# A change to a kernel

A Trainium2 kernel in Tile for eight cores. Each change is traced through the code before it is run; then its result is given, and at the end why.

## The inputs

From the reference program:

~~~python
D_MODEL = 2048
BATCH = 1
SEQ = 256
DEPTH = 4
GRID_W = 64
CTX_LEN = 256
N_MIXERS = 3
EPS = 1e-6
F_GROUPS = 4
M_HEADS = 8
M_DQK = D_MODEL // (2 * M_HEADS)
M_DV = D_MODEL // M_HEADS
M_QK = M_HEADS * M_DQK
M_V = M_HEADS * M_DV
M_CHUNK = 64
M_IN = 2 * M_QK + 3 * M_V + 4 * M_HEADS
A_HEADS = 16
A_KV = 4
A_HD = 128
A_GROUP = A_HEADS // A_KV
A_Q = A_HEADS * A_HD
A_KVW = A_KV * A_HD
A_IN = 2 * A_Q + 2 * A_KVW
A_BLOCK = 128
A_ROT_AXIS = A_HD // 2
ROPE_THETA = 10000.0
N_FNET = (DEPTH + 2) // 3
N_MLSTM = (DEPTH + 1) // 3
N_ATTN = DEPTH // 3
kernel_name = 'hybrid_fnet_mlstm_gqa_prefix_dit'
_drawn_inputs = setup_float32
def setup_float32(seed: int = 0) -> dict:
    key = jax.random.key(0)
    ks = jax.random.split(key, 20)
    D = D_MODEL
    nrm = lambda k, shape, s: jax.random.normal(k, shape, jnp.float32) * s
    f_bias = jnp.linspace(3.0, 6.0, M_HEADS, dtype=jnp.float32)
    base = jnp.stack([jnp.zeros_like(f_bias), f_bias, jnp.zeros_like(f_bias), f_bias])
    b_gate = (base[None] + nrm(ks[11], (N_MLSTM, 4, M_HEADS), 0.1)).reshape(N_MLSTM, 4 * M_HEADS)
    return {
        'x': nrm(ks[0], (BATCH, SEQ, D), 1.0),
        'c': nrm(ks[1], (BATCH, D), 1.0),
        'ctx': nrm(ks[2], (BATCH, CTX_LEN, D), 1.0),
        'c_ctx': nrm(ks[3], (D,), 1.0),
        'ada_w': nrm(ks[4], (DEPTH, D, 3 * D), 0.5 * D ** -0.5),
        'ada_b': nrm(ks[5], (DEPTH, 3 * D), 0.01),
        'norm_g': 1.0 + nrm(ks[6], (DEPTH, D), 0.02),
        'fnet_w_gate': nrm(ks[7], (N_FNET, D, D), D ** -0.5),
        'fnet_w_out': nrm(ks[8], (N_FNET, D, D), D ** -0.5),
        'mlstm_w_in': nrm(ks[9], (N_MLSTM, D, M_IN), D ** -0.5),
        'mlstm_b_gate': b_gate,
        'mlstm_hn': 1.0 + nrm(ks[12], (N_MLSTM, M_V), 0.02),
        'mlstm_w_out': nrm(ks[13], (N_MLSTM, M_V, D), M_V ** -0.5),
        'attn_w_in': nrm(ks[14], (N_ATTN, D, A_IN), D ** -0.5),
        'attn_qn': 1.0 + nrm(ks[15], (N_ATTN, A_HD), 0.02),
        'attn_kn': 1.0 + nrm(ks[16], (N_ATTN, A_HD), 0.02),
        'attn_w_out': nrm(ks[17], (N_ATTN, A_Q, D), A_Q ** -0.5),
        'final_g': 1.0 + nrm(ks[18], (D,), 0.02),
    }
def setup_float32(seed=0):
    import zlib
    import numpy as np
    out = dict(_drawn_inputs(seed))
    spreads = {}
    factors = {'ada_b': 3.548,
     'norm_g': 4.366,
     'mlstm_hn': 8.0,
     'attn_qn': 8.0,
     'attn_kn': 8.0,
     'final_g': 2.84}
    for name, (base, spread) in spreads.items():
        noise = np.random.default_rng([zlib.crc32(name.encode()), seed]).standard_normal(out[name].shape)
        drawn = base * np.exp(spread * noise) if base else spread * noise
        out[name] = __import__('jax').numpy.asarray(drawn.astype(out[name].dtype))
    for name, factor in factors.items():
        out[name] = (out[name] * factor).astype(out[name].dtype)
    return out
def setup_inputs():
    return {k: jnp.asarray(v).astype(jnp.bfloat16) for k, v in setup_float32(0).items()}
~~~

## The kernel

This version passes the check below. Parts that the changes do not touch are left out, as marked.

~~~python
import numpy as np
import concourse.bass as bass
from concourse import mybir
F32 = mybir.dt.float32
F16 = mybir.dt.float16
BF16 = mybir.dt.bfloat16
AF = mybir.ActivationFunctionType
OP = mybir.AluOpType
AX = mybir.AxisListType
D = 2048
KT = 16
P = 128
T = 256
GROUPS = [list(range(8))]
EPS = 1e-6
MID_SCALE = 1.0 / 64.0
def input_shard_spec():
    cols = ("core_a", "core_b", "hbm")
    return {
        "x": (None, None, cols),
        "ctx": (None, None, cols),
        "norm_g": (None, cols),
        "fnet_w_gate": (None, None, cols),
        "fnet_w_out": (None, None, cols),
        "mlstm_hn": (None, cols),
        "mlstm_w_out": (None, None, cols),
        "attn_w_out": (None, None, cols),
    }
def _hi_lo(a):
    hi = a.astype(np.float16)
    lo = (a - hi.astype(np.float64)).astype(np.float16)
    return hi, lo
def _constants(nc):
    c = {}
    c["ident32"] = nc.inline_tensor(np.eye(P, dtype=np.float32), name="c_ident32")
# ... lines 36 to 39 left out
    for par in range(2):
        sl = slice(256 * par, 256 * par + 256)
        halves.append(np.concatenate([np.cos(ang)[:, sl], np.sin(ang)[:, sl]], axis=1))
    td = np.stack(halves)
    hi, lo = _hi_lo(td)
    c["td_hi"] = nc.inline_tensor(hi, name="c_td_hi")
    c["td_lo"] = nc.inline_tensor(lo, name="c_td_lo")
    t = np.arange(256)
    angt = 2 * np.pi * ((t[:, None] * t[None, :]) % 256) / 256
    tt = np.concatenate([np.cos(angt), -np.sin(angt)], axis=1)
    hi, lo = _hi_lo(tt)
    c["tt_hi"] = nc.inline_tensor(hi, name="c_tt_hi")
    c["tt_lo"] = nc.inline_tensor(lo, name="c_tt_lo")
# ... lines 53 to 62 left out
    c["cos"] = nc.inline_tensor(np.cos(ra).astype(np.float32), name="c_cos")
    c["sin"] = nc.inline_tensor(np.sin(ra).astype(np.float32), name="c_sin")
    c["onehot"] = nc.inline_tensor(np.eye(8, dtype=np.float32), name="c_onehot")
    return c
def kernel(tc, ins, outs):
    nc = tc.nc
    cst = _constants(nc)
    pid = nc.sync.partition_id()
# ... lines 71 to 85 left out
    ):
        def psA(shape=(P, 512), dt=F32):
            return pa.tile(list(shape), dt, name="psA", tag="A")
        def psB(shape=(P, 512), dt=F32):
            return pb.tile(list(shape), dt, name="psB", tag="B")
        def psC(shape=(P, 512), dt=F32):
            return pc.tile(list(shape), dt, name="psC", tag="C")
        def load(pool, shape, dt, src, name, eng=None, tag=None):
            t = pool.tile(list(shape), dt, name=name, **({"tag": tag} if tag else {}))
            (eng or nc.sync).dma_start(out=t[:], in_=src)
            return t
        mm = nc.tensor.matmul
        ident32 = load(cp, [P, P], F32, cst["ident32"][:, :], "ident32", nc.scalar)
        ident16 = load(cp, [P, P], F16, cst["ident16"][:, :], "ident16", nc.scalar)
        ccol = cp.tile([P, 2, KT], BF16, name="ccol")
        nc.scalar.dma_start(out=ccol[:, 0, :], in_=ins["c"][0].rearrange("(p k) -> p k", p=P))
        nc.scalar.dma_start(out=ccol[:, 1, :], in_=ins["c_ctx"].rearrange("(p k) -> p k", p=P))
        xin = {}
        for s, nm in (("C", "ctx"), ("L", "x")):
            xin[s] = load(kp, [P, 2, 256], BF16, ins[nm][0].rearrange("(b p) f -> p b f", p=P), "xin" + s, tag="xin" + s)
        prow = cp.tile([16, 256], BF16, name="prow")
# ... lines 107 to 113 left out
        def load_ada(i, j):
            t = ap_.tile([P, KT, 256], BF16, name=f"ada{i}{j}", tag="ada")
            nc.sync.dma_start(
                out=t[:],
                in_=ins["ada_w"][i].rearrange("(p k) c -> p k c", k=KT)[:, :, bass.ds(pid * 256 + j * D, 256)],
            )
            ada_chunks[i, j] = t
        def load_w(src, n, name, tag=None, eng=None):
            return load(wp, [P, KT, n], BF16, src, name, eng, tag)
        kview = lambda a: a.rearrange("(k p) c -> p k c", p=P)
        load_ada(0, 1)
        load_ada(0, 0)
        wg0 = load_w(kview(ins["fnet_w_gate"][0]), 256, "wg0", tag="wg")
        td_hi = load(cp, [P, 4, 512], F16, cst["td_hi"][bass.ds(pid % 2, 1), :, :].rearrange("o (k p) c -> p (o k) c", p=P), "td_hi")
        td_lo = load(cp, [P, 4, 512], F16, cst["td_lo"][bass.ds(pid % 2, 1), :, :].rearrange("o (k p) c -> p (o k) c", p=P), "td_lo", tag="td_lo")
        tt_hi = load(cp, [P, 2, 512], F16, cst["tt_hi"].rearrange("(k p) c -> p k c", p=P), "tt_hi")
        tt_lo = load(cp, [P, 2, 512], F16, cst["tt_lo"].rearrange("(k p) c -> p k c", p=P), "tt_lo")
        load_ada(0, 2)
        wo0 = load_w(kview(ins["fnet_w_out"][0]), 256, "wo0", tag="wo")
        ones32 = cp.tile([P, P], F32, name="ones32")
        nc.vector.memset(ones32[:], 1.0)
        mhalf = cp.tile([P, 8], F32, name="mhalf")
        nc.gpsimd.memset(mhalf[:], -0.5)
        ident16b = cp.tile([P, P], BF16, name="ident16b")
        nc.vector.tensor_copy(out=ident16b[:], in_=ident16[:])
        pcol = cp.tile([P, 2, 16], F32, name="pcol")
# ... lines 140 to 143 left out
        fgcol = cp.tile([P, 2], F32, name="fgcol")
# ... lines 145 to 148 left out
        sc = cp.tile([P, KT, 4], F16, name="sc")
        th = cp.tile([P, 2, KT], F32, name="cth")
        sc32 = cp.tile([P, 2, KT], F32, name="sc32")
# ... lines 152 to 157 left out
        SI = {"L": 0, "C": 1}
        adav = {}
        def ada(i, j):
            w = ada_chunks[i, j]
            ps = psC()
            for m in range(2):
                for k in range(KT):
                    mm(ps[:, m * 4:m * 4 + 4], w[:, k, m * 128:(m + 1) * 128], sc[:, k, :], start=(k == 0), stop=(k == KT - 1))
            v = cp.tile([P, 2, 2], F32, name=f"adav{i}{j}")
            lo = sp.tile([P, 2, 2], F32, name="adalo")
            pv = ps[:, 0:8].rearrange("p (m h s) -> p m h s", m=2, h=2)
            nc.vector.tensor_copy(out=lo[:], in_=pv[:, :, 1, :])
            nc.vector.tensor_tensor(out=v[:], in0=pv[:, :, 0, :], in1=lo[:], op=OP.add)
            for m in range(2):
                nc.vector.tensor_scalar(out=v[:, m, :], in0=v[:, m, :], scalar1=pcol[:, m, i * 3 + j:i * 3 + j + 1], scalar2=(1.0 if j == 1 else 0.0), op0=OP.add, op1=OP.add)
                if j == 1:
                    nc.vector.tensor_scalar(out=v[:, m, :], in0=v[:, m, :], scalar1=pcol[:, m, 12 + i:13 + i], scalar2=None, op0=OP.mult)
            adav[i, j] = v
        xT = {}
        for s in "CL":
            xT[s] = kp.tile([P, 2, T], F32, name="xT" + s)
# ... lines 179 to 182 left out
            nc.vector.tensor_copy(out=xT[s][:], in_=pt[:])
        def gather(pairs, stream):
            with tc.collective(replica_groups=GROUPS, shared_outs=[o[:] for o, _ in pairs], sems=len(pairs), stream=stream) as cc:
                incs = []
                for (o, a), sem in zip(pairs, cc.sems):
                    incs.append(cc.remote_dma_broadcast_einops(o[:], a[:], remote_sem=sem, repeat="R p f -> S p R f"))
                for (o, a), sem, n in zip(pairs, cc.sems, incs):
                    cc.wait_inc(sem, n, acquire=[o[:]])
        def row_rstd(s):
            sq = f2.tile([P, 2, T], F32, name="sq", tag="F")
            nc.scalar.activation(out=sq[:], in_=xT[s][:], func=AF.Square)
            ps = psC()
            for b in range(2):
                for m in range(2):
                    mm(ps[:, b:b + 1], sq[:, m, b * 128:(b + 1) * 128], ones32[:, 0:1], start=(m == 0), stop=(m == 1))
            st = sp.tile([P, 2], F32, name="st" + s)
            nc.vector.tensor_copy(out=st[:], in_=ps[:, 0:2])
            sts = sp.tile([P, 8, 2], F32, name="sts" + s)
            gather([(sts, st)], s)
            ms = sp.tile([P, 2], F32, name="ms" + s)
            nc.vector.tensor_reduce(out=ms[:], in_=sts[:].rearrange("p r b -> p b r"), axis=AX.X, op=OP.add)
            nc.vector.tensor_scalar(out=ms[:], in0=ms[:], scalar1=1.0 / D, scalar2=EPS, op0=OP.mult, op1=OP.add)
            rs = sp.tile([P, 2], F32, name="rs" + s)
            nc.gpsimd.tensor_tensor(out=rs[:], in0=ms[:], in1=mhalf[:, 0:2], op=OP.pow)
            dg = s1.tile([P, 2, P], F32, name="dg" + s)
            for b in range(2):
                nc.vector.tensor_scalar(out=dg[:, b, :], in0=ident32[:], scalar1=rs[:, b:b + 1], scalar2=None, op0=OP.mult)
            pr = psB()
            mm(pr[:, 0:256], ones32[:], dg[:].rearrange("p b t -> p (b t)"), start=True, stop=True)
            return pr
        def bcast2(ap, n):
            return ap.rearrange("p (o t) -> p o t", o=1).broadcast_to([P, n, 256])
        def make_h(i, s, lo):
            pr = row_rstd(s)
            t = f2.tile([P, 2, T], F32, name="ht", tag="F")
            nc.vector.tensor_tensor(out=t[:], in0=xT[s][:], in1=bcast2(pr[:, 0:256], 2), op=OP.mult)
            hi = s1.tile([P, 512], F16, name="hi" + s)
            si = SI[s]
            a, b = adav[i, 1], adav[i, 0]
            if not lo:
                for m in range(2):
                    nc.vector.tensor_scalar(out=hi[:, m * 256:(m + 1) * 256], in0=t[:, m, :], scalar1=a[:, m, si:si + 1], scalar2=b[:, m, si:si + 1], op0=OP.mult, op1=OP.add)
                H = evp.tile([P, 8, 512], F16, name="Hh" + s)
                gather([(H, hi)], s)
                return H, None
            for m in range(2):
                nc.vector.tensor_scalar(out=t[:, m, :], in0=t[:, m, :], scalar1=a[:, m, si:si + 1], scalar2=b[:, m, si:si + 1], op0=OP.mult, op1=OP.add)
            return split_gather(t, s, "H")
        def split_gather(t, s, nm):
            hi = s1.tile([P, 512], F16, name="hi" + s)
            lw = s1.tile([P, 512], F16, name="lw" + s)
            tf = t[:].rearrange("p m t -> p (m t)")
            nc.scalar.activation(out=hi[:], in_=tf, func=AF.Copy)
            nc.vector.tensor_tensor(out=lw[:], in0=tf, in1=hi[:], op=OP.subtract)
            H = evp.tile([P, 8, 512], F16, name=nm + "h" + s, tag="Hh" + s)
            L = evp.tile([P, 8, 512], F16, name=nm + "l" + s, tag="Hl" + s)
            gather([(H, hi), (L, lw)], s)
            return H, L
        def kslice(H, k, a=0, n=256):
            o = (k % 2) * 256 + a
            return H[:, k // 2, o:o + n]
        def proj_T(w, c0, H, L, ps_ap):
            parts = [H] if L is None else [H, L]
            n = len(parts) * KT
            q = 0
            for h in parts:
                for k in range(KT):
                    mm(ps_ap, w[:, k, c0:c0 + 128], kslice(h, k), start=(q == 0), stop=(q == n - 1))
                    q += 1
        def silu2(ps_ap, name):
            th = f2.tile([P, 512], F32, name="zth", tag="F")
            nc.scalar.activation(out=th[:], in_=ps_ap, func=AF.Tanh, scale=0.5)
            z = f2.tile([P, 512], F32, name=name, tag="F")
            nc.vector.scalar_tensor_tensor(out=z[:], in0=th[:], scalar=1.0, in1=ps_ap, op0=OP.add, op1=OP.mult)
            return z
        def residual(i, s, w, H, L, gscale):
            g = adav[i, 2]
            si = SI[s]
            gs = sp.tile([P, 2], F32, name="gs" + s)
            nc.vector.tensor_scalar(out=gs[:], in0=g[:, :, si], scalar1=gscale, scalar2=None, op0=OP.mult)
            ps = psA()
            for m in range(2):
                proj_T(w, m * 128, H, L, ps[:, m * 256:(m + 1) * 256])
            for m in range(2):
                nc.vector.scalar_tensor_tensor(out=xT[s][:, m, :], in0=ps[:, m * 256:(m + 1) * 256], scalar=gs[:, m:m + 1], in1=xT[s][:, m, :], op0=OP.mult, op1=OP.add)
        grp = (pid_v // 2) * 2
        RS512 = float(1.0 / np.sqrt(512.0))
        def fnet_mid(s, H, L, wg):
            both = L is not None
            hg = s1.tile([P, 2, 512], F16, name="hg", tag="hg")
            nc.vector.tensor_copy(out=hg[:], in_=H[:, bass.ds(grp, 2), :])
            srcs = [hg]
            if both:
                lg = s1.tile([P, 2, 512], F16, name="lg", tag="lg")
                nc.vector.tensor_copy(out=lg[:], in_=L[:, bass.ds(grp, 2), :])
            psz = psA()
            for m in range(2):
                proj_T(wg, m * 128, H, L, psz[:, m * 256:(m + 1) * 256])
            zz = silu2(psz[:], "zz" + s)
            passes = [(hg, td_hi)] + ([(lg, td_hi), (hg, td_lo)] if both else [])
            ph, pl = [], []
            for b in range(2):
                ps = psA()
                n = len(passes) * 4
                q = 0
                for hsrc, tab in passes:
                    for k in range(4):
                        mm(ps[:], kslice(hsrc, k, b * 128, 128), tab[:, k, :], start=(q == 0), stop=(q == n - 1))
                        q += 1
                h = sp.tile([P, 512], F16, name=f"ph{b}", tag=f"q{b}")
                nc.scalar.activation(out=h[:], in_=ps[:], func=AF.Copy, scale=RS512)
                ph.append(h)
                if both:
                    l = sp.tile([P, 512], F16, name=f"pl{b}", tag=f"q{2 + b}")
                    nc.vector.scalar_tensor_tensor(out=l[:], in0=ps[:], scalar=RS512, in1=h[:], op0=OP.mult, op1=OP.subtract)
                    pl.append(l)
            passes = [(ph, tt_hi)] + ([(pl, tt_hi), (ph, tt_lo)] if both else [])
            psy = psA()
            for m in range(2):
                n = len(passes) * 4
                q = 0
                for src, tab in passes:
                    for b in range(2):
                        for cs in range(2):
                            mm(psy[:, m * 256:(m + 1) * 256], src[b][:, cs * 256 + m * 128:cs * 256 + m * 128 + 128], tab[:, b, cs * 256:cs * 256 + 256], start=(q == 0), stop=(q == n - 1))
                            q += 1
            c0 = 0.5 / 16.0 * MID_SCALE
            if both:
                t = f2.tile([P, 2, T], F32, name="ht", tag="F")
                nc.vector.scalar_tensor_tensor(out=t[:].rearrange("p m t -> p (m t)"), in0=psy[:], scalar=c0, in1=zz[:], op0=OP.mult, op1=OP.mult)
                return split_gather(t, s, "M")
            hi = s1.tile([P, 512], F16, name="hi" + s)
            nc.vector.scalar_tensor_tensor(out=hi[:], in0=psy[:], scalar=c0, in1=zz[:], op0=OP.mult, op1=OP.mult)
            M = evp.tile([P, 8, 512], F16, name="Mh" + s, tag="Hh" + s)
            gather([(M, hi)], s)
            return M, None
        ada(0, 1)
        ada(0, 0)
        HH = {s: make_h(0, s, True) for s in "CL"}
        load_ada(1, 1)
        load_ada(1, 0)
        mw = ins["mlstm_w_in"][0].rearrange("(k p) c -> p k c", p=P)
        wgt = load_w(mw[:, :, 6144:6176], 32, "wgt")
        wqk = wp.tile([P, KT, 256], BF16, name="wqk", tag="wqk")
        nc.sync.dma_start(out=wqk[:, :, 0:128], in_=mw[:, :, bass.ds(pid * 128, 128)])
        nc.sync.dma_start(out=wqk[:, :, 128:256], in_=mw[:, :, bass.ds(pid * 128 + 1024, 128)])
        wvo = wp.tile([P, KT, 512], BF16, name="wvo")
        nc.sync.dma_start(out=wvo[:, :, 0:256], in_=mw[:, :, bass.ds(pid * 256 + 2048, 256)])
        nc.sync.dma_start(out=wvo[:, :, 256:512], in_=mw[:, :, bass.ds(pid * 256 + 4096, 256)])
        wz1 = load_w(mw[:, :, bass.ds(pid * 256 + 6176, 256)], 256, "wz1", tag="wz1")
        load_ada(1, 2)
        wo1 = load_w(kview(ins["mlstm_w_out"][0]), 256, "wo1")
# ... lines 335 to 343 left out
        MM = {s: fnet_mid(s, *HH[s], wg0) for s in "CL"}
        ada(0, 2)
        ada(1, 1)
# ... lines 347 to 350 left out
        load_ada(2, 1)
        load_ada(2, 0)
        aw = ins["attn_w_in"][0].rearrange("(k p) c -> p k c", p=P)
        wkv2 = wp.tile([P, KT, 256], BF16, name="wkv2")
        kvc = (pid // 2) * 128
        nc.sync.dma_start(out=wkv2[:, :, 0:128], in_=aw[:, :, bass.ds(kvc + 2048, 128)])
        nc.sync.dma_start(out=wkv2[:, :, 128:256], in_=aw[:, :, bass.ds(kvc + 2560, 128)])
        wq2 = load_w(aw[:, :, bass.ds(pid * 256, 256)], 256, "wq2", tag="wg")
        wz2 = load_w(aw[:, :, bass.ds(pid * 256 + 3072, 256)], 256, "wz2")
        load_ada(2, 2)
        wo2 = load_w(kview(ins["attn_w_out"][0]), 256, "wo2", tag="wo")
        st = {}
        def mlstm_mid(s, H, L):
            lat = s == "L"
            psg = psC()
            for b in range(2):
                q = 0
                for h in (H, L):
                    for k in range(KT):
                        mm(psg[:, b * 32:(b + 1) * 32], kslice(h, k, b * 128, 128), wgt[:, k, :], start=(q == 0), stop=(q == 2 * KT - 1))
                        q += 1
            g = sp.tile([P, 2, 32], F32, name="g")
            nc.vector.tensor_tensor(out=g[:], in0=psg[:, 0:64].rearrange("p (b c) -> p b c", b=2), in1=bgate[:].rearrange("p (o c) -> p o c", o=1).broadcast_to([P, 2, 32]), op=OP.add)
            nc.vector.tensor_tensor(out=g[:].rearrange("p b (q h) -> p (b q) h", h=8), in0=g[:].rearrange("p b (q h) -> p (b q) h", h=8), in1=oneh[:].rearrange("p (o h) -> p o h", o=1).broadcast_to([P, 8, 8]), op=OP.mult)
            gs = sp.tile([P, 2, 4], F32, name="gsel")
# ... lines 376 to 378 left out
            ab = sp.tile([P, 2, 2], F32, name="ab")
# ... lines 380 to 382 left out
            lf = sp.tile([P, 2, 2], F32, name="lf")
# ... lines 384 to 394 left out
            bc = kp.tile([P, 6], F32, name="bc" + s)
            nc.vector.tensor_copy(out=bc[:], in_=psb[:, 0:6])
            u = kp.tile([P, 2, 2], F32, name="u" + s)
# ... lines 398 to 402 left out
            ur = f2.tile([1, 512], F32, name="ur", tag="F")
            nc.scalar.activation(out=ur[:], in_=psr[0:1, :], func=AF.Copy)
            M = f2.tile([1, 512], F32, name="Mrow", tag="F")
# ... lines 406 to 408 left out
            if not lat:
                m0 = kp.tile([1, 2], F32, name="m0")
# ... lines 411 to 413 left out
                uc = kp.tile([P, 2, 2], F32, name="uc")
# ... lines 415 to 420 left out
            fl = sp.tile([P, 4], F32, name="fl")
# ... lines 422 to 431 left out
            qk_h = kp.tile([P, 512], F16, name="qkh" + s, tag="xin" + s)
            qk_l = kp.tile([P, 512], F16, name="qkl" + s, tag="qkl" + s)
# ... lines 434 to 436 left out
            v = kp.tile([P, 2, 257], F16, name="v" + s)
            nc.vector.memset(v[:, :, 256:257], 1.0)
            so = s1.tile([P, 2, 256], F32, name="so")
            zz = s1.tile([P, 2, 256], F32, name="zz1")
# ... lines 441 to 450 left out
            thz = f2.tile([P, 512], F32, name="zth", tag="F")
# ... lines 452 to 458 left out
            plos = {ss: s1.tile([P, 2, 2, 256], F16, name="plo" + ss, tag=("hg" if ss == s else "lg")) for ss in {b_[0]: 0 for b_ in blocks}}
            for (ss, sb) in blocks:
# ... lines 461 to 466 left out
                p32 = f2.tile([P, 2, 256], F32, name="p32", tag="F")
                p16 = sp.tile([P, 2, 256], F16, name=f"p16{ss}{sb}", tag=f"q{(ss == s) * 2 + sb}")
                E = f2.tile([P, 2, 256], F32, name="E", tag="F")
# ... lines 470 to 492 left out
            mid = s1.tile([P, 2, 256], F16, name="mtok")
            for b in range(2):
                nums = []
                for d in range(2):
# ... lines 497 to 508 left out
                    dn = sp.tile([P, 1], F32, name=f"dn{d}")
                    da = sp.tile([P, 1], F32, name=f"da{d}")
# ... lines 511 to 513 left out
                    rd = sp.tile([P, 1], F32, name=f"rd{d}")
                    nc.vector.reciprocal(out=rd[:], in_=dn[:])
                    nums.append((pn, rd))
                h = f1.tile([P, 256], F32, name="hh", tag="G")
# ... lines 518 to 520 left out
                sq = f1.tile([P, 256], F32, name="hsq", tag="G")
                ssq = sp.tile([P, 1], F32, name="hss")
                nc.scalar.activation(out=sq[:], in_=h[:], func=AF.Square, accum_out=ssq[:])
                nc.vector.tensor_scalar(out=ssq[:], in0=ssq[:], scalar1=0.25 / 256.0, scalar2=EPS, op0=OP.mult, op1=OP.add)
                rr = sp.tile([P, 1], F32, name="hrr")
# ... lines 526 to 531 left out
            hi = s1.tile([P, 512], F16, name="hi" + s)
            nc.vector.tensor_scalar(out=hi[:], in0=pt[:].rearrange("p m t -> p (m t)"), scalar1=0.25, scalar2=None, op0=OP.mult)
            Mv = evp.tile([P, 8, 512], F16, name="Mh" + s, tag="Hh" + s)
            gather([(Mv, hi)], s)
            return Mv
        for s in "CL":
            MM[s] = mlstm_mid(s, *HH[s])
# ... lines 539 to 544 left out
        wg3 = load_w(kview(ins["fnet_w_gate"][1]), 256, "wg3", tag="wqk")
        load_ada(3, 1)
        load_ada(3, 0)
        load_ada(3, 2)
        wo3 = load_w(kview(ins["fnet_w_out"][1]), 256, "wo3", tag="wz1")
        tabs = cp.tile([P, 2, 4, 2, 64], F32, name="tabs", tag="td_lo")
        def rope_tab(nb, qi):
            t = tabs[:, qi, :, :, :]
            nv = nb[:].rearrange("p (f w) -> p f w", w=2)
            for w in range(2):
                gb = nv[:, :, w].rearrange("p (o f) -> p o f", o=1).broadcast_to([P, 2, 64])
                nc.gpsimd.tensor_tensor(out=t[:, w * 2, :, :], in0=cosT[:], in1=gb, op=OP.mult)
                nc.gpsimd.tensor_tensor(out=t[:, w * 2 + 1, :, :], in0=sinT[:], in1=gb, op=OP.mult)
            return t
        qtab = rope_tab(qnb, 0)
        ktab = rope_tab(knb, 1)
        kT = kp.tile([P, 512], F16, name="kT", tag="qklC")
        v2 = kp.tile([P, 4, 128], F16, name="v2", tag="xinC")
        qT = kp.tile([P, 2, 256], F16, name="qT", tag="qklL")
        def head_rstd(src_list):
            n = len(src_list)
            ss = sp.tile([P, 3], F32, name="qss")
            for i_, a in enumerate(src_list):
                junk = sp.tile([P, P], F32, name="qjunk")
                nc.scalar.activation(out=junk[:], in_=a, func=AF.Square, accum_out=ss[:, i_:i_ + 1])
            nc.vector.tensor_scalar(out=ss[:, 0:n], in0=ss[:, 0:n], scalar1=1.0 / 128, scalar2=EPS, op0=OP.mult, op1=OP.add)
            r = sp.tile([P, 3], F32, name="qr")
            nc.gpsimd.tensor_tensor(out=r[:, 0:n], in0=ss[:, 0:n], in1=mhalf[:, 0:n], op=OP.pow)
            return r
        H = HH["C"][0]
        for b in range(2):
            ps = psA()
            for k in range(KT):
                mm(ps[:, 0:256], kslice(H, k, b * 128, 128), wkv2[:, k, :], start=(k == 0), stop=(k == KT - 1))
            nc.scalar.activation(out=v2[:, 2 + b, :], in_=ps[:, 128:256], func=AF.Copy)
            r = head_rstd([ps[:, 0:128]])
            kk = sp.tile([P, P], F16, name="kk")
# ... lines 582 to 585 left out
        H = HH["L"][0]
        def rope(src, tab, b, nh, r, r0, dst):
            sv = src.rearrange("p (h f w) -> p h f w", h=nh, w=2)
            e, o = sv[:, :, :, 0], sv[:, :, :, 1]
            tb = lambda q: tab[:, q, b, :].rearrange("p (o f) -> p o f", o=1).broadcast_to([P, nh, 64])
            t1 = f1.tile([P, nh, 64], F32, name=f"rt1{nh}", tag="G")
            t2 = f1.tile([P, nh, 64], F32, name=f"rt2{nh}", tag="G")
            res = f1.tile([P, nh, 64, 2], F32, name=f"rres{nh}", tag="G")
            nc.vector.tensor_tensor(out=t1[:], in0=e, in1=tb(0), op=OP.mult)
            nc.vector.tensor_tensor(out=t2[:], in0=o, in1=tb(3), op=OP.mult)
            nc.vector.tensor_tensor(out=res[:, :, :, 0], in0=t1[:], in1=t2[:], op=OP.subtract)
            nc.vector.tensor_tensor(out=t1[:], in0=e, in1=tb(1), op=OP.mult)
            nc.vector.tensor_tensor(out=t2[:], in0=o, in1=tb(2), op=OP.mult)
            nc.vector.tensor_tensor(out=res[:, :, :, 1], in0=t1[:], in1=t2[:], op=OP.add)
            for h in range(nh):
                nc.vector.tensor_scalar(out=dst[:, h, :], in0=res[:, h, :, :].rearrange("p f w -> p (f w)"), scalar1=r[:, r0 + h:r0 + h + 1], scalar2=None, op0=OP.mult)
        for b in range(2):
# ... lines 603 to 609 left out
            qq = sp.tile([P, 2, P], F16, name="qq")
            kk = sp.tile([P, 1, P], F16, name="kkl")
# ... lines 612 to 619 left out
        pz = psA()
        for m in range(2):
            proj_T(wz2, m * 128, H, None, pz[:, m * 256:(m + 1) * 256])
        zz2 = silu2(pz[:], "zz2")
        isc = float(A_SCALE)
        hi = s1.tile([P, 512], F16, name="hiL")
        for h in range(2):
            PT = sp.tile([P, 4, 256], F16, name="PT")
            for b in range(2):
                ps = psA()
                mm(ps[:], qT[:, h, b * 128:(b + 1) * 128], kT[:], start=True, stop=True)
                mx = sp.tile([P, 1], F32, name="mx")
                nc.vector.tensor_reduce(out=mx[:], in_=ps[:], axis=AX.X, op=OP.max)
                nc.vector.tensor_scalar(out=mx[:], in0=mx[:], scalar1=-isc, scalar2=None, op0=OP.mult)
                pr = f1.tile([P, 512], F16, name="pr", tag="G")
                sm = sp.tile([P, 1], F32, name="sm")
                nc.scalar.activation(out=pr[:], in_=ps[:], func=AF.Exp, scale=isc, bias=mx[:], accum_out=sm[:])
                rsm = sp.tile([P, 1], F32, name="rsm")
# ... lines 638 to 647 left out
        M2 = evp.tile([P, 8, 512], F16, name="M2", tag="HhL")
# ... lines 649 to 653 left out
        HL = make_h(3, "L", False)
# ... lines 655 to 657 left out
        pr = row_rstd("L")
        t = f2.tile([P, 2, T], F32, name="ht", tag="F")
        nc.vector.tensor_tensor(out=t[:], in0=xT["L"][:], in1=bcast2(pr[:, 0:256], 2), op=OP.mult)
        fo = f1.tile([P, 2, T], BF16, name="fo", tag="G")
# ... lines 662 to 667 left out
        ot = f1.tile([P, 512], BF16, name="ot", tag="G")
        nc.vector.tensor_copy(out=ot[:], in_=pt[:].rearrange("p b f -> p (b f)"))
        OT = evp.tile([P, 8, 512], BF16, name="OT", tag="HhC")
# ... lines 671 to 676 left out
A_SCALE = 128 ** -0.5
~~~

## The check

Each version is built for the chip and then run in the instruction-level simulator with its race detector on. The run must end, and the outputs must be finite and agree with the reference within bounds. A version can fail by a data race, a semaphore race, a deadlock, NaN or inf, wrong values, a read of memory that it has not written, or a refusal by the build. The simulator fills memory that was never written with NaN and refuses most reads of bytes that still belong to an earlier tile. Tile gives a tile its slot at its first write; tiles of one tag take their slots in the order in which the code first writes them, while other ready work may be reordered; a deadlock over slots is found when the kernel is built.

## Change 1, to the kernel above

~~~diff
--- before.py
+++ after.py
@@ -20,7 +20,6 @@
         "x": (None, None, cols),
         "ctx": (None, None, cols),
         "norm_g": (None, cols),
-        "fnet_w_gate": (None, None, cols),
         "fnet_w_out": (None, None, cols),
         "mlstm_hn": (None, cols),
         "mlstm_w_out": (None, None, cols),
@@ -38,7 +37,7 @@
     ang = 2 * np.pi * ((d[:, None] * d[None, :]) % 512) / 512
     halves = []
     for par in range(2):
-        sl = slice(256 * par, 256 * par + 256)
+        sl = slice(128 * par, 128 * par + 129)
         halves.append(np.concatenate([np.cos(ang)[:, sl], np.sin(ang)[:, sl]], axis=1))
     td = np.stack(halves)
     hi, lo = _hi_lo(td)
@@ -46,7 +45,7 @@
     c["td_lo"] = nc.inline_tensor(lo, name="c_td_lo")
     t = np.arange(256)
     angt = 2 * np.pi * ((t[:, None] * t[None, :]) % 256) / 256
-    tt = np.concatenate([np.cos(angt), -np.sin(angt)], axis=1)
+    tt = np.concatenate([np.cos(angt), -np.sin(angt), np.sin(angt)], axis=1)
     hi, lo = _hi_lo(tt)
     c["tt_hi"] = nc.inline_tensor(hi, name="c_tt_hi")
     c["tt_lo"] = nc.inline_tensor(lo, name="c_tt_lo")
@@ -101,6 +100,7 @@
         nc.scalar.dma_start(out=ccol[:, 0, :], in_=ins["c"][0].rearrange("(p k) -> p k", p=P))
         nc.scalar.dma_start(out=ccol[:, 1, :], in_=ins["c_ctx"].rearrange("(p k) -> p k", p=P))
         xin = {}
+        st0 = cp.tile([P, 4], F32, name="st0")
         for s, nm in (("C", "ctx"), ("L", "x")):
             xin[s] = load(kp, [P, 2, 256], BF16, ins[nm][0].rearrange("(b p) f -> p b f", p=P), "xin" + s, tag="xin" + s)
         prow = cp.tile([16, 256], BF16, name="prow")
@@ -111,25 +111,38 @@
         nc.sync.dma_start(out=prow[12:16, :], in_=ins["norm_g"][:, :])
         fg = load(cp, [1, 256], BF16, ins["final_g"].rearrange("(o c) -> o c", o=1)[:, bass.ds(pid * 256, 256)], "fg")
         ada_chunks = {}
-        def load_ada(i, j):
+        def load_ada(i, j, after=None):
             t = ap_.tile([P, KT, 256], BF16, name=f"ada{i}{j}", tag="ada")
-            nc.sync.dma_start(
-                out=t[:],
-                in_=ins["ada_w"][i].rearrange("(p k) c -> p k c", k=KT)[:, :, bass.ds(pid * 256 + j * D, 256)],
-            )
+            dma(t[:], ins["ada_w"][i].rearrange("(p k) c -> p k c", k=KT)[:, :, bass.ds(pid * 256 + j * D, 256)], after)
             ada_chunks[i, j] = t
-        def load_w(src, n, name, tag=None, eng=None):
-            return load(wp, [P, KT, n], BF16, src, name, eng, tag)
+        def dma(out, in_, after=None):
+            ins_ = nc.sync.dma_start(out=out, in_=in_)
+            if after is not None:
+                tc.add_manual_dep(ins_.ins, after.ins.name, mybir.DependencyInfo(mybir.DependencyClass.Sync, mybir.DependencyReason.DATA), reason="pace")
+            return ins_
+        def load_w(src, n, name, tag=None, after=None):
+            t = wp.tile([P, KT, n], BF16, name=name, **({"tag": tag} if tag else {}))
+            dma(t[:], src, after)
+            return t
+        def load_gate(j, name, tag, after=None):
+            t = wp.tile([P, KT, 256], BF16, name=name, tag=tag)
+            v = ins["fnet_w_gate"][j].rearrange("(k p) c -> p k c", p=P)
+            g0 = (pid // 2) * 512
+            dma(t[:, :, 0:128], v[:, :, bass.ds(g0 + (pid % 2) * 128, 128)], after)
+            dma(t[:, :, 128:256], v[:, :, bass.ds(g0 + 384 - (pid % 2) * 128, 128)], after)
+            return t
+        def load_mix_out(j, name, tag, after=None):
+            t = wp.tile([P, KT, 256], BF16, name=name, tag=tag)
+            v = ins["fnet_w_out"][j].rearrange("(g w) c -> w g c", g=4)
+            tv = t[:].rearrange("p (g q) c -> p g q c", q=4)
+            for q, blk in enumerate((0, 3, 1, 2)):
+                dma(tv[:, :, q, :], v[blk * 128:(blk + 1) * 128, :, :], after)
+            return t
         kview = lambda a: a.rearrange("(k p) c -> p k c", p=P)
         load_ada(0, 1)
         load_ada(0, 0)
-        wg0 = load_w(kview(ins["fnet_w_gate"][0]), 256, "wg0", tag="wg")
-        td_hi = load(cp, [P, 4, 512], F16, cst["td_hi"][bass.ds(pid % 2, 1), :, :].rearrange("o (k p) c -> p (o k) c", p=P), "td_hi")
-        td_lo = load(cp, [P, 4, 512], F16, cst["td_lo"][bass.ds(pid % 2, 1), :, :].rearrange("o (k p) c -> p (o k) c", p=P), "td_lo", tag="td_lo")
-        tt_hi = load(cp, [P, 2, 512], F16, cst["tt_hi"].rearrange("(k p) c -> p k c", p=P), "tt_hi")
-        tt_lo = load(cp, [P, 2, 512], F16, cst["tt_lo"].rearrange("(k p) c -> p k c", p=P), "tt_lo")
-        load_ada(0, 2)
-        wo0 = load_w(kview(ins["fnet_w_out"][0]), 256, "wo0", tag="wo")
+        td_hi = load(cp, [P, 4, 258], F16, cst["td_hi"][bass.ds(pid % 2, 1), :, :].rearrange("o (k p) c -> p (o k) c", p=P), "td_hi")
+        td_lo = load(cp, [P, 4, 258], F16, cst["td_lo"][bass.ds(pid % 2, 1), :, :].rearrange("o (k p) c -> p (o k) c", p=P), "td_lo", tag="td_lo")
         ones32 = cp.tile([P, P], F32, name="ones32")
         nc.vector.memset(ones32[:], 1.0)
         mhalf = cp.tile([P, 8], F32, name="mhalf")
@@ -156,6 +169,7 @@
         nc.vector.tensor_copy(out=scr[:, 0:2, :], in_=sc32[:])
         nc.vector.tensor_tensor(out=scr[:, 2:4, :], in0=sc32[:], in1=scr[:, 0:2, :], op=OP.subtract)
         SI = {"L": 0, "C": 1}
+        anch = {}
         adav = {}
         def ada(i, j):
             w = ada_chunks[i, j]
@@ -188,6 +202,18 @@
                     incs.append(cc.remote_dma_broadcast_einops(o[:], a[:], remote_sem=sem, repeat="R p f -> S p R f"))
                 for (o, a), sem, n in zip(pairs, cc.sems, incs):
                     cc.wait_inc(sem, n, acquire=[o[:]])
+        def rstd_rows(sts, n, nm):
+            ms = sp.tile([P, n], F32, name="ms" + nm)
+            nc.vector.tensor_reduce(out=ms[:], in_=sts[:].rearrange("p r b -> p b r"), axis=AX.X, op=OP.add)
+            nc.vector.tensor_scalar(out=ms[:], in0=ms[:], scalar1=1.0 / D, scalar2=EPS, op0=OP.mult, op1=OP.add)
+            rs = sp.tile([P, n], F32, name="rs" + nm)
+            nc.gpsimd.tensor_tensor(out=rs[:], in0=ms[:], in1=mhalf[:, 0:n], op=OP.pow)
+            dg = s1.tile([P, n, P], F32, name="dg" + nm)
+            for b in range(n):
+                nc.vector.tensor_scalar(out=dg[:, b, :], in0=ident32[:], scalar1=rs[:, b:b + 1], scalar2=None, op0=OP.mult)
+            pr = psB()
+            mm(pr[:, 0:n * 128], ones32[:], dg[:].rearrange("p b t -> p (b t)"), start=True, stop=True)
+            return pr
         def row_rstd(s):
             sq = f2.tile([P, 2, T], F32, name="sq", tag="F")
             nc.scalar.activation(out=sq[:], in_=xT[s][:], func=AF.Square)
@@ -199,23 +225,19 @@
             nc.vector.tensor_copy(out=st[:], in_=ps[:, 0:2])
             sts = sp.tile([P, 8, 2], F32, name="sts" + s)
             gather([(sts, st)], s)
-            ms = sp.tile([P, 2], F32, name="ms" + s)
-            nc.vector.tensor_reduce(out=ms[:], in_=sts[:].rearrange("p r b -> p b r"), axis=AX.X, op=OP.add)
-            nc.vector.tensor_scalar(out=ms[:], in0=ms[:], scalar1=1.0 / D, scalar2=EPS, op0=OP.mult, op1=OP.add)
-            rs = sp.tile([P, 2], F32, name="rs" + s)
-            nc.gpsimd.tensor_tensor(out=rs[:], in0=ms[:], in1=mhalf[:, 0:2], op=OP.pow)
-            dg = s1.tile([P, 2, P], F32, name="dg" + s)
-            for b in range(2):
-                nc.vector.tensor_scalar(out=dg[:, b, :], in0=ident32[:], scalar1=rs[:, b:b + 1], scalar2=None, op0=OP.mult)
-            pr = psB()
-            mm(pr[:, 0:256], ones32[:], dg[:].rearrange("p b t -> p (b t)"), start=True, stop=True)
-            return pr
+            return rstd_rows(sts, 2, s)[:, 0:256]
+        for q, s in enumerate("CL"):
+            for b in range(2):
+                junk = f1.tile([P, 256], F32, name="junk0", tag="G")
+                nc.scalar.activation(out=junk[:], in_=xin[s][:, b, :], func=AF.Square, accum_out=st0[:, q * 2 + b:q * 2 + b + 1])
+        sts0 = cp.tile([P, 8, 4], F32, name="sts0")
+        gather([(sts0, st0)], "C")
         def bcast2(ap, n):
             return ap.rearrange("p (o t) -> p o t", o=1).broadcast_to([P, n, 256])
-        def make_h(i, s, lo):
-            pr = row_rstd(s)
+        def make_h(i, s, lo, rows=None):
+            pr = row_rstd(s) if rows is None else rows
             t = f2.tile([P, 2, T], F32, name="ht", tag="F")
-            nc.vector.tensor_tensor(out=t[:], in0=xT[s][:], in1=bcast2(pr[:, 0:256], 2), op=OP.mult)
+            anch["h", i, s] = nc.vector.tensor_tensor(out=t[:], in0=xT[s][:], in1=bcast2(pr, 2), op=OP.mult)
             hi = s1.tile([P, 512], F16, name="hi" + s)
             si = SI[s]
             a, b = adav[i, 1], adav[i, 0]
@@ -247,8 +269,10 @@
             q = 0
             for h in parts:
                 for k in range(KT):
-                    mm(ps_ap, w[:, k, c0:c0 + 128], kslice(h, k), start=(q == 0), stop=(q == n - 1))
+                    i_ = mm(ps_ap, w[:, k, c0:c0 + 128], kslice(h, k), start=(q == 0), stop=(q == n - 1))
+                    first = i_ if q == 0 else first
                     q += 1
+            return first
         def silu2(ps_ap, name):
             th = f2.tile([P, 512], F32, name="zth", tag="F")
             nc.scalar.activation(out=th[:], in_=ps_ap, func=AF.Tanh, scale=0.5)
@@ -262,7 +286,8 @@
             nc.vector.tensor_scalar(out=gs[:], in0=g[:, :, si], scalar1=gscale, scalar2=None, op0=OP.mult)
             ps = psA()
             for m in range(2):
-                proj_T(w, m * 128, H, L, ps[:, m * 256:(m + 1) * 256])
+                i_ = proj_T(w, m * 128, H, L, ps[:, m * 256:(m + 1) * 256])
+                anch.setdefault(("out", i, s), i_)
             for m in range(2):
                 nc.vector.scalar_tensor_tensor(out=xT[s][:, m, :], in0=ps[:, m * 256:(m + 1) * 256], scalar=gs[:, m:m + 1], in1=xT[s][:, m, :], op0=OP.mult, op1=OP.add)
         grp = (pid_v // 2) * 2
@@ -270,15 +295,11 @@
         def fnet_mid(s, H, L, wg):
             both = L is not None
             hg = s1.tile([P, 2, 512], F16, name="hg", tag="hg")
-            nc.vector.tensor_copy(out=hg[:], in_=H[:, bass.ds(grp, 2), :])
+            anch["hg", s] = nc.vector.tensor_copy(out=hg[:], in_=H[:, bass.ds(grp, 2), :])
             srcs = [hg]
             if both:
                 lg = s1.tile([P, 2, 512], F16, name="lg", tag="lg")
                 nc.vector.tensor_copy(out=lg[:], in_=L[:, bass.ds(grp, 2), :])
-            psz = psA()
-            for m in range(2):
-                proj_T(wg, m * 128, H, L, psz[:, m * 256:(m + 1) * 256])
-            zz = silu2(psz[:], "zz" + s)
             passes = [(hg, td_hi)] + ([(lg, td_hi), (hg, td_lo)] if both else [])
             ph, pl = [], []
             for b in range(2):
@@ -287,15 +308,25 @@
                 q = 0
                 for hsrc, tab in passes:
                     for k in range(4):
-                        mm(ps[:], kslice(hsrc, k, b * 128, 128), tab[:, k, :], start=(q == 0), stop=(q == n - 1))
+                        i_ = mm(ps[:, 0:258], kslice(hsrc, k, b * 128, 128), tab[:, k, :], start=(q == 0), stop=(q == n - 1))
+                        anch.setdefault(("dft", s, both), i_)
                         q += 1
-                h = sp.tile([P, 512], F16, name=f"ph{b}", tag=f"q{b}")
-                nc.scalar.activation(out=h[:], in_=ps[:], func=AF.Copy, scale=RS512)
+                pv = ps[:, 0:258].rearrange("p (c f) -> p c f", c=2)
+                h = sp.tile([P, 2, 2, 128], F16, name=f"ph{b}", tag=f"q{b}")
+                views = [pv[:, :, 0:128], pv[:, :, 128:0:-1]]
+                for m in range(2):
+                    nc.scalar.activation(out=h[:, m, :, :], in_=views[m], func=AF.Copy, scale=RS512)
                 ph.append(h)
                 if both:
-                    l = sp.tile([P, 512], F16, name=f"pl{b}", tag=f"q{2 + b}")
-                    nc.vector.scalar_tensor_tensor(out=l[:], in0=ps[:], scalar=RS512, in1=h[:], op0=OP.mult, op1=OP.subtract)
+                    l = sp.tile([P, 2, 2, 128], F16, name=f"pl{b}", tag=f"q{2 + b}")
+                    for m in range(2):
+                        nc.vector.scalar_tensor_tensor(out=l[:, m, :, :], in0=views[m], scalar=RS512, in1=h[:, m, :, :], op0=OP.mult, op1=OP.subtract)
                     pl.append(l)
+            psz = psA()
+            for m in range(2):
+                i_ = proj_T(wg, m * 128, H, L, psz[:, m * 256:(m + 1) * 256])
+                anch.setdefault(("z", s, both), i_)
+            zz = silu2(psz[:], "zz" + s)
             passes = [(ph, tt_hi)] + ([(pl, tt_hi), (ph, tt_lo)] if both else [])
             psy = psA()
             for m in range(2):
@@ -304,7 +335,7 @@
                 for src, tab in passes:
                     for b in range(2):
                         for cs in range(2):
-                            mm(psy[:, m * 256:(m + 1) * 256], src[b][:, cs * 256 + m * 128:cs * 256 + m * 128 + 128], tab[:, b, cs * 256:cs * 256 + 256], start=(q == 0), stop=(q == n - 1))
+                            mm(psy[:, m * 256:(m + 1) * 256], src[b][:, m, cs, :], tab[:, b, (cs + m * cs) * 256:(cs + m * cs) * 256 + 256], start=(q == 0), stop=(q == n - 1))
                             q += 1
             c0 = 0.5 / 16.0 * MID_SCALE
             if both:
@@ -318,20 +349,13 @@
             return M, None
         ada(0, 1)
         ada(0, 0)
-        HH = {s: make_h(0, s, True) for s in "CL"}
-        load_ada(1, 1)
-        load_ada(1, 0)
-        mw = ins["mlstm_w_in"][0].rearrange("(k p) c -> p k c", p=P)
-        wgt = load_w(mw[:, :, 6144:6176], 32, "wgt")
-        wqk = wp.tile([P, KT, 256], BF16, name="wqk", tag="wqk")
-        nc.sync.dma_start(out=wqk[:, :, 0:128], in_=mw[:, :, bass.ds(pid * 128, 128)])
-        nc.sync.dma_start(out=wqk[:, :, 128:256], in_=mw[:, :, bass.ds(pid * 128 + 1024, 128)])
-        wvo = wp.tile([P, KT, 512], BF16, name="wvo")
-        nc.sync.dma_start(out=wvo[:, :, 0:256], in_=mw[:, :, bass.ds(pid * 256 + 2048, 256)])
-        nc.sync.dma_start(out=wvo[:, :, 256:512], in_=mw[:, :, bass.ds(pid * 256 + 4096, 256)])
-        wz1 = load_w(mw[:, :, bass.ds(pid * 256 + 6176, 256)], 256, "wz1", tag="wz1")
-        load_ada(1, 2)
-        wo1 = load_w(kview(ins["mlstm_w_out"][0]), 256, "wo1")
+        rows0 = rstd_rows(sts0, 4, "0")
+        HH = {s: make_h(0, s, True, rows0[:, q * 256:(q + 1) * 256]) for q, s in enumerate("CL")}
+        tt_hi = cp.tile([P, 2, 768], F16, name="tt_hi")
+        tt_lo = cp.tile([P, 2, 768], F16, name="tt_lo")
+        dma(tt_hi[:], cst["tt_hi"].rearrange("(k p) c -> p k c", p=P), anch["h", 0, "L"])
+        dma(tt_lo[:], cst["tt_lo"].rearrange("(k p) c -> p k c", p=P), anch["h", 0, "L"])
+        wg0 = load_gate(0, "wg0", "wg", anch["h", 0, "L"])
         tri = load(cp, [P, 2 * P], F32, cst["tri"][:, :], "tri", nc.scalar)
         mask = load(cp, [P, 512], BF16, cst["mask"][:, :], "mask", nc.scalar)
         cosT = load(cp, [P, 2, 64], F32, cst["cos"].rearrange("(b p) f -> p b f", p=P), "cosT", nc.scalar)
@@ -341,34 +365,43 @@
         hnb = load(cp, [P, 256], BF16, ins["mlstm_hn"][0:1, :].partition_broadcast(P), "hnb", nc.scalar)
         qnb = load(cp, [P, P], BF16, ins["attn_qn"][0:1, :].partition_broadcast(P), "qnb", nc.scalar)
         knb = load(cp, [P, P], BF16, ins["attn_kn"][0:1, :].partition_broadcast(P), "knb", nc.scalar)
-        MM = {s: fnet_mid(s, *HH[s], wg0) for s in "CL"}
+        MM = {}
+        MM["C"] = fnet_mid("C", *HH["C"], wg0)
+        load_ada(0, 2, anch["dft", "C", True])
+        wo0 = load_mix_out(0, "wo0", "wo", anch["dft", "C", True])
+        MM["L"] = fnet_mid("L", *HH["L"], wg0)
         ada(0, 2)
+        mw = ins["mlstm_w_in"][0].rearrange("(k p) c -> p k c", p=P)
+        A = anch["z", "L", True]
+        load_ada(1, 1, A)
+        load_ada(1, 0, A)
+        wgt = load_w(mw[:, :, 6144:6176], 32, "wgt", None, A)
+        wqk = wp.tile([P, KT, 256], BF16, name="wqk", tag="wqk")
+        dma(wqk[:, :, 0:128], mw[:, :, bass.ds(pid * 128, 128)], A)
         ada(1, 1)
         ada(1, 0)
         for s in "CL":
             residual(0, s, wo0, *MM[s], 1.0 / MID_SCALE)
             HH[s] = make_h(1, s, True)
-        load_ada(2, 1)
-        load_ada(2, 0)
-        aw = ins["attn_w_in"][0].rearrange("(k p) c -> p k c", p=P)
-        wkv2 = wp.tile([P, KT, 256], BF16, name="wkv2")
-        kvc = (pid // 2) * 128
-        nc.sync.dma_start(out=wkv2[:, :, 0:128], in_=aw[:, :, bass.ds(kvc + 2048, 128)])
-        nc.sync.dma_start(out=wkv2[:, :, 128:256], in_=aw[:, :, bass.ds(kvc + 2560, 128)])
-        wq2 = load_w(aw[:, :, bass.ds(pid * 256, 256)], 256, "wq2", tag="wg")
-        wz2 = load_w(aw[:, :, bass.ds(pid * 256 + 3072, 256)], 256, "wz2")
-        load_ada(2, 2)
-        wo2 = load_w(kview(ins["attn_w_out"][0]), 256, "wo2", tag="wo")
+        A = anch["out", 0, "C"]
+        dma(wqk[:, :, 128:256], mw[:, :, bass.ds(pid * 128 + 1024, 128)], A)
+        wvo = wp.tile([P, KT, 512], BF16, name="wvo")
+        dma(wvo[:, :, 0:256], mw[:, :, bass.ds(pid * 256 + 2048, 256)], A)
+        A = anch["out", 0, "L"]
+        dma(wvo[:, :, 256:512], mw[:, :, bass.ds(pid * 256 + 4096, 256)], A)
         st = {}
-        def mlstm_mid(s, H, L):
+        def mlstm_mid(s, H, L, hook):
             lat = s == "L"
             psg = psC()
+            anch["m", s] = None
             for b in range(2):
                 q = 0
                 for h in (H, L):
                     for k in range(KT):
-                        mm(psg[:, b * 32:(b + 1) * 32], kslice(h, k, b * 128, 128), wgt[:, k, :], start=(q == 0), stop=(q == 2 * KT - 1))
+                        i_ = mm(psg[:, b * 32:(b + 1) * 32], kslice(h, k, b * 128, 128), wgt[:, k, :], start=(q == 0), stop=(q == 2 * KT - 1))
+                        anch["m", s] = anch["m", s] or i_
                         q += 1
+            hook(anch["m", s])
             g = sp.tile([P, 2, 32], F32, name="g")
             nc.vector.tensor_tensor(out=g[:], in0=psg[:, 0:64].rearrange("p (b c) -> p b c", b=2), in1=bgate[:].rearrange("p (o c) -> p o c", o=1).broadcast_to([P, 2, 32]), op=OP.add)
             nc.vector.tensor_tensor(out=g[:].rearrange("p b (q h) -> p (b q) h", h=8), in0=g[:].rearrange("p b (q h) -> p (b q) h", h=8), in1=oneh[:].rearrange("p (o h) -> p o h", o=1).broadcast_to([P, 8, 8]), op=OP.mult)
@@ -534,19 +567,33 @@
             Mv = evp.tile([P, 8, 512], F16, name="Mh" + s, tag="Hh" + s)
             gather([(Mv, hi)], s)
             return Mv
-        for s in "CL":
-            MM[s] = mlstm_mid(s, *HH[s])
+        aw = ins["attn_w_in"][0].rearrange("(k p) c -> p k c", p=P)
+        wz1 = wp.tile([P, KT, 256], BF16, name="wz1", tag="wz1")
+        kvc = (pid // 2) * 128
+        def hook_c(A):
+            dma(wz1[:], mw[:, :, bass.ds(pid * 256 + 6176, 256)], A)
+            load_ada(1, 2, A)
+            dma(wo1[:], kview(ins["mlstm_w_out"][0]), A)
+            dma(wkv2[:, :, 0:128], aw[:, :, bass.ds(kvc + 2048, 128)], A)
+            dma(wkv2[:, :, 128:256], aw[:, :, bass.ds(kvc + 2560, 128)], A)
+        W2 = {}
+        def hook_l(A):
+            load_ada(2, 1, A)
+            load_ada(2, 0, A)
+            W2["q"] = load_w(aw[:, :, bass.ds(pid * 256, 256)], 256, "wq2", "wg", A)
+            W2["z"] = load_w(aw[:, :, bass.ds(pid * 256 + 3072, 256)], 256, "wz2", None, A)
+            W2["o"] = load_w(kview(ins["attn_w_out"][0]), 256, "wo2", "wo", A)
+        wo1 = wp.tile([P, KT, 256], BF16, name="wo1")
+        wkv2 = wp.tile([P, KT, 256], BF16, name="wkv2")
+        MM["C"] = mlstm_mid("C", *HH["C"], hook_c)
+        MM["L"] = mlstm_mid("L", *HH["L"], hook_l)
+        wq2, wz2, wo2 = W2["q"], W2["z"], W2["o"]
         ada(1, 2)
         ada(2, 1)
         ada(2, 0)
         for s in "CL":
             residual(1, s, wo1, MM[s], None, 1.0)
             HH[s] = make_h(2, s, False)
-        wg3 = load_w(kview(ins["fnet_w_gate"][1]), 256, "wg3", tag="wqk")
-        load_ada(3, 1)
-        load_ada(3, 0)
-        load_ada(3, 2)
-        wo3 = load_w(kview(ins["fnet_w_out"][1]), 256, "wo3", tag="wz1")
         tabs = cp.tile([P, 2, 4, 2, 64], F32, name="tabs", tag="td_lo")
         def rope_tab(nb, qi):
             t = tabs[:, qi, :, :, :]
@@ -571,11 +618,13 @@
             r = sp.tile([P, 3], F32, name="qr")
             nc.gpsimd.tensor_tensor(out=r[:, 0:n], in0=ss[:, 0:n], in1=mhalf[:, 0:n], op=OP.pow)
             return r
+        A = None
         H = HH["C"][0]
         for b in range(2):
             ps = psA()
             for k in range(KT):
-                mm(ps[:, 0:256], kslice(H, k, b * 128, 128), wkv2[:, k, :], start=(k == 0), stop=(k == KT - 1))
+                i_ = mm(ps[:, 0:256], kslice(H, k, b * 128, 128), wkv2[:, k, :], start=(k == 0), stop=(k == KT - 1))
+                A = A or i_
             nc.scalar.activation(out=v2[:, 2 + b, :], in_=ps[:, 128:256], func=AF.Copy)
             r = head_rstd([ps[:, 0:128]])
             kk = sp.tile([P, P], F16, name="kk")
@@ -583,6 +632,9 @@
             pt = psB((P, 512), F16)
             nc.tensor.transpose(pt[:, 0:128], kk[:], ident16[:])
             nc.vector.tensor_copy(out=kT[:, 256 + b * 128:256 + (b + 1) * 128], in_=pt[:, 0:128])
+        load_ada(2, 2, A)
+        load_ada(3, 1, A)
+        wg3 = load_gate(1, "wg3", "wqk", A)
         H = HH["L"][0]
         def rope(src, tab, b, nh, r, r0, dst):
             sv = src.rearrange("p (h f w) -> p h f w", h=nh, w=2)
@@ -619,8 +671,11 @@
             nc.vector.tensor_copy(out=qT[:, :, b * 128:(b + 1) * 128], in_=pt[:, 128:384].rearrange("p (h t) -> p h t", h=2))
         pz = psA()
         for m in range(2):
-            proj_T(wz2, m * 128, H, None, pz[:, m * 256:(m + 1) * 256])
+            anch["z2"] = proj_T(wz2, m * 128, H, None, pz[:, m * 256:(m + 1) * 256])
         zz2 = silu2(pz[:], "zz2")
+        load_ada(3, 0, anch["z2"])
+        load_ada(3, 2, anch["z2"])
+        wo3 = load_mix_out(1, "wo3", "wz1", anch["z2"])
         isc = float(A_SCALE)
         hi = s1.tile([P, 512], F16, name="hiL")
         for h in range(2):
@@ -657,7 +712,7 @@
         residual(3, "L", wo3, M3, None, 1.0 / MID_SCALE)
         pr = row_rstd("L")
         t = f2.tile([P, 2, T], F32, name="ht", tag="F")
-        nc.vector.tensor_tensor(out=t[:], in0=xT["L"][:], in1=bcast2(pr[:, 0:256], 2), op=OP.mult)
+        nc.vector.tensor_tensor(out=t[:], in0=xT["L"][:], in1=bcast2(pr, 2), op=OP.mult)
         fo = f1.tile([P, 2, T], BF16, name="fo", tag="G")
         for m in range(2):
             nc.vector.tensor_scalar(out=fo[:, m, :], in0=t[:, m, :], scalar1=fgcol[:, m:m + 1], scalar2=None, op0=OP.mult)
~~~

### Trace

**Step 1. Hunks in order.**
- Spec: `fnet_w_gate` loses its column shard.
- Tables: `td` becomes 129 columns per half (258 per parity). `tt` gains `+sin` (768).
- `st0` [P,4] joins pool `cp`.
- Loaders: `dma`, `load_w`, `load_gate` and `load_mix_out` take an optional manual dependency. The early wg0, tt, ada(0,2) and wo0 loads leave.
- `rstd_rows` is factored out. `junk0` (tag G), `sts0` and a first gather on stream "C" are new. `make_h` takes ready rows.
- `proj_T` returns its first matmul; `residual` records it.
- `fnet_mid`: the DFT runs first over 258 columns, `h`/`l` become [P,2,2,128] with a reversed view, psz moves later, and the table index depends on `m`.
- Main body: loads move behind anchors and into `hook_c`/`hook_l`. wg3, wo3 and the ada(2,2) and ada(3,*) loads move later. The last norm uses `pr` as an AP.

**Step 2. Does the half table yield all 512 columns?** Parity 0 has columns 0..128, parity 1 has 128..256. `pv[:, :, 0:128]` gives 0..127 or 128..255. `pv[:, :, 128:0:-1]` visits 128, 127, ..., 1. For parity 0 entry 128 stands for column 512-128=384 and entry 1 for 511: block 3 ascending. For parity 1 entry 128 is column 256, mirrored to 256, and entry 1 is column 129, mirrored to 383: block 2. Cosine is equal under the mirror and sine changes sign. `(cs + m*cs)*256` is 0 and 256 for m=0, 0 and 512 for m=1. Offset 512 holds `np.sin(angt)`, so the negated sine meets a negated table. Signs agree.

**Step 3. Does the gate match those columns?** `load_gate` takes `g0 + (pid % 2) * 128` and `g0 + 384 - (pid % 2) * 128`. pid 0: 0 and 384. pid 3: 512+128=640 and 512+256=768. pid 7: 1664 and 1792, ending at 1920. pid 6: 1536 and 1920, ending at 2048. The tensor must be full width; the removed spec line makes it so. Blocks match step 2 and m=0/1 in `psz`.

**Step 4. Does the output weight match the gathered order?** `kslice(H,k)` takes rank k//2, half k%2. For k=4g+q: q=0 is even rank m0, block 0; q=1 even rank m1, block 3; q=2 odd rank m0, block 1; q=3 block 2. `enumerate((0, 3, 1, 2))` is that order. `v[blk*128:...]` is [128,4,256] and `tv[:, :, q, :]` is [128,4,256]. Four DMAs write disjoint strips, together all of wo0; the same holds for wo3, which follows layer 3's `fnet_mid`.

**Step 5. Shapes and banks.** `ps[:, 0:258]` is 1032 bytes, inside a 2 KiB bank. `views[m]` and `h[:, m, :, :]` are both [P,2,128]. The reversed read starts at element 128 of each 129 and stops at 1, inside written columns. It is an element step of -1 along the partition, fp32 from PSUM by ScalarE and VectorE; the Trainium skill's VectorE page counts step ±1 among its patterns. Writes go to SBUF F16. `src[b][:, m, cs, :]` is [P,128]; both m of `h` and `l` are written before psy.

**Step 6. Initial statistics.** `xin[s][:, b, :]` has tokens on partitions and the core's 256 columns along the free dimension, so the accumulator gives a per-token partial sum. Columns q*2+b = 0..3 are all written before the gather. `rstd_rows` reduces eight ranks to [P,4]; `mhalf` has 8 columns, so `0:4` is in range. The matmul writes 512 fp32, exactly one bank. `rows0[:, 0:256]` serves C and `256:512` L, matching `enumerate("CL")`. GpSimd touches only `ms`, `mhalf` and `rs`, all SBUF. No other psB call stands between `rows0` and its two readers. Stream "C" is used by the same code order on every core.

**Step 7. Could the manual dependency form a cycle?** `tc.add_manual_dep(ins_.ins, after.ins.name, ...)` makes the DMA wait for an instruction already traced. Every anchor precedes its use: ("h",0,"L") before tt and wg0; ("dft","C",True) before wo0; ("z","L",True) before ada(1,1); ("out",0,"C") and ("out",0,"L") after the residual loop; ("m",s) inside `mlstm_mid`; `A` of the context K loop before ada(2,2), ada(3,1) and wg3; "z2" before ada(3,0), ada(3,2) and wo3. None needs a byte the DMA it releases will bring: `z` L reads wg0, while its successors bring ada(1,*), wgt and half of wqk. A waiting sync queue holds only later DMAs: loads and the final store. No cycle appears in code order.

**Step 8. Slots.** The ada first writes run (0,1),(0,0),(0,2),(1,1),(1,0),(1,2),(2,1),(2,0),(2,2),(3,1),(3,0),(3,2). Loads now come nearer their users, and at hook_l at most (1,2),(2,1),(2,0) are pending. The ap_ depth is in the omitted pool lines, but earlier code asked for at least as many pending loads. Tag wg: wg0 is last read in the L mid, before hook_l writes wq2. Tag wo: wo0 is finished in residual 0 before wo2. Tag wqk: both mlstm mids precede wg3. Tag wz1: likewise before wo3. Tag td_lo: both full-precision mids precede `tabs`. These close in favour of the change.

**Step 9. Are the moved tiles written before their reads?** `wz1`, `wo1` and `wkv2` are created before `mlstm_mid("C", ...)` is called, so the closure finds them. `hook_c` runs after the gate matmuls and before the rest of that body; the z projection reads only after wz1's DMA. wqk halves arrive after ("z","L",True) and ("out",0,"C"), wvo halves after the two residual anchors, all ahead of mlstm. `W2` is filled in `hook_l` before `wq2, wz2, wo2` are taken. tt_hi and tt_lo precede the first `fnet_mid`. wg3, ada(2,2) and ada(3,1) follow the context K loop.

**Step 10. psz order.** The A tag is now b0, b1, psz, psy. Each DFT bank is emptied into `h` and `l` before psy needs them, and psz is consumed by `silu2`. psz's two column groups finish one after the other, so the second start flag meets no open partial sum.

**Step 11. Python values and space.** `first` is bound at q=0 before any `else first`. `bcast2(pr, 2)` receives [P,256] in both uses. Growth: tt +2048 bytes, dg0 +2048, td_hi -2032, td_lo's slot still 4096 because of `tabs`, the rest a few hundred. That is about 2 KiB; the pool lines are omitted, so no total forms.

**Step 12. Weighing.** No fault was followed to an end. The riskiest new access is the reversed PSUM read `pv[:, :, 128:0:-1]`; it stays within the 129 columns written by `mm(ps[:, 0:258], ...)`, and `(cs + m * cs) * 256` supplies its sign. What remains is whether the builder takes the negative slice and the `Sync` manual edge, with a small space risk. The forecast is that the version passes.

Verdict before the run: it passes the check (chance of passing: 79 in 100).

### Result

The version passed the check.

## Why change 1 passed

A near version read memory that it had not written, or went out of bounds:

~~~text
concourse.bass_interp.WorkerFailure: Worker process crashed during simulation: 1 (exit code 1), 2 (exit code 1), 3 (exit code 1), 4 (exit code 1), 5 (exit code 1), 6 (exit code 1), 7 (exit code 1), 8 (exit code 1)
Worker 1 raised RuntimeError: Attempt to read data for sbuf tensor wz1_1025 (id: 125) accessed memory that's uninitialized
(The other workers' errors are in this exception's `raised`, and on stderr.)
~~~

From that version to this one:

~~~diff
--- before.py
+++ after.py
@@ -391,5 +391,5 @@
         dma(wvo[:, :, 256:512], mw[:, :, bass.ds(pid * 256 + 4096, 256)], A)
         st = {}
-        def mlstm_mid(s, H, L):
+        def mlstm_mid(s, H, L, hook):
             lat = s == "L"
             psg = psC()
@@ -402,4 +402,5 @@
                         anch["m", s] = anch["m", s] or i_
                         q += 1
+            hook(anch["m", s])
             g = sp.tile([P, 2, 32], F32, name="g")
             nc.vector.tensor_tensor(out=g[:], in0=psg[:, 0:64].rearrange("p (b c) -> p b c", b=2), in1=bgate[:].rearrange("p (o c) -> p o c", o=1).broadcast_to([P, 2, 32]), op=OP.add)
@@ -569,20 +570,23 @@
         aw = ins["attn_w_in"][0].rearrange("(k p) c -> p k c", p=P)
         wz1 = wp.tile([P, KT, 256], BF16, name="wz1", tag="wz1")
-        MM["C"] = mlstm_mid("C", *HH["C"])
-        A = anch["m", "C"]
-        dma(wz1[:], mw[:, :, bass.ds(pid * 256 + 6176, 256)], A)
-        load_ada(1, 2, A)
-        wo1 = load_w(kview(ins["mlstm_w_out"][0]), 256, "wo1", None, A)
+        kvc = (pid // 2) * 128
+        def hook_c(A):
+            dma(wz1[:], mw[:, :, bass.ds(pid * 256 + 6176, 256)], A)
+            load_ada(1, 2, A)
+            dma(wo1[:], kview(ins["mlstm_w_out"][0]), A)
+            dma(wkv2[:, :, 0:128], aw[:, :, bass.ds(kvc + 2048, 128)], A)
+            dma(wkv2[:, :, 128:256], aw[:, :, bass.ds(kvc + 2560, 128)], A)
+        W2 = {}
+        def hook_l(A):
+            load_ada(2, 1, A)
+            load_ada(2, 0, A)
+            W2["q"] = load_w(aw[:, :, bass.ds(pid * 256, 256)], 256, "wq2", "wg", A)
+            W2["z"] = load_w(aw[:, :, bass.ds(pid * 256 + 3072, 256)], 256, "wz2", None, A)
+            W2["o"] = load_w(kview(ins["attn_w_out"][0]), 256, "wo2", "wo", A)
+        wo1 = wp.tile([P, KT, 256], BF16, name="wo1")
         wkv2 = wp.tile([P, KT, 256], BF16, name="wkv2")
-        kvc = (pid // 2) * 128
-        dma(wkv2[:, :, 0:128], aw[:, :, bass.ds(kvc + 2048, 128)], A)
-        dma(wkv2[:, :, 128:256], aw[:, :, bass.ds(kvc + 2560, 128)], A)
-        MM["L"] = mlstm_mid("L", *HH["L"])
-        A = anch["m", "L"]
-        load_ada(2, 1, A)
-        load_ada(2, 0, A)
-        wq2 = load_w(aw[:, :, bass.ds(pid * 256, 256)], 256, "wq2", "wg", A)
-        wz2 = load_w(aw[:, :, bass.ds(pid * 256 + 3072, 256)], 256, "wz2", None, A)
-        wo2 = load_w(kview(ins["attn_w_out"][0]), 256, "wo2", "wo", A)
+        MM["C"] = mlstm_mid("C", *HH["C"], hook_c)
+        MM["L"] = mlstm_mid("L", *HH["L"], hook_l)
+        wq2, wz2, wo2 = W2["q"], W2["z"], W2["o"]
         ada(1, 2)
         ada(2, 1)
~~~

The easiest place to break is the moved weight loads. `wz1` is now created empty and filled by `dma(wz1[:], ...)` paced on `anch["m", s]`, a matmul that exists only once `mlstm_mid` is being traced. Tile derives dependencies from the order in which the code traces accesses, so a load must be traced before its reader. `hook(anch["m", s])` stands right after the gate matmuls and before the rest of the body, so the load of `wz1` precedes the z projection (in omitted lines) and the manual edge still has its anchor.

The near version called `mlstm_mid("C", *HH["C"])` first and only then ran `dma(wz1[:], ...)`. The context pass therefore read the tile with no earlier writer, and every worker stopped; worker 1's message names `wz1_1025` as uninitialized. The rule, writer before reader in traced order, comes from the message and Tile's access tracking.

The mirrored half transform holds too: `pv[:, :, 128:0:-1]` stays within the 129 columns written, and the `np.sin(angt)` block chosen by `(cs + m * cs) * 256` restores the sign. `load_gate` and `load_mix_out` use the same block order.

The trace in hindsight. The forecast was right. Step 9 decided it: "`hook_c` runs after the gate matmuls and before the rest of that body" is exactly what the near version lacked. Steps 2 to 4 close the table, gate and output order; recounting pids 0, 3, 6 and 7 and blocks 0, 3, 1, 2 agrees.

Step 8 is right in "at hook_l at most (1,2),(2,1),(2,0) are pending": `ada(1, 2)` is called after both mids, so those three are pending. One slip is in step 7: "ada(1,*)" is too wide, since the `z` anchor of L paces only (1,1) and (1,0), while (1,2) is loaded in `hook_c`; its finding of no cycle is not touched. 

Step 8's `ap_` depth, step 9's z projection and step 11's space rested on left-out lines. The pass settles, for build and simulator, the negative slice, the `Sync` edge, slots and space; on a chip they are not run.

To carry over. When a Tile load is delayed behind an anchor created inside a function, check that the load is traced after the anchor but before that same call's first read of the tile.
